# A change to a kernel

A Trainium2 kernel in Tile. Each change is traced through the code before it is run; then its result is given, and at the end why.

## The inputs

From the reference program:

~~~python
D_MODEL = 1024
BATCH = 1
SEQ = 2048
DEPTH = 1
CTX_LEN = 256
GRID_W = 64
RET_HEADS = 4
RET_DK = 128
RET_DV = 128
RET_CHUNK = 128
RET_W = RET_HEADS * RET_DV
RET_SCALE = RET_DK ** -0.5
ATT_HEADS = 8
ATT_KV_HEADS = 2
ATT_GROUP = ATT_HEADS // ATT_KV_HEADS
ATT_HD = 64
ATT_W = ATT_HEADS * ATT_HD
ATT_SCALE = ATT_HD ** -0.5
Q_BLOCK = 128
MIX_W = RET_W + ATT_W
D_FF = 4 * D_MODEL
ROPE_BASE = 10000.0
EPS = 1e-6
RQ_OFF = 0
RK_OFF = RQ_OFF + RET_HEADS * RET_DK
RV_OFF = RK_OFF + RET_HEADS * RET_DK
RG_OFF = RV_OFF + RET_W
AQ_OFF = RG_OFF + RET_W
AK_OFF = AQ_OFF + ATT_W
AV_OFF = AK_OFF + ATT_KV_HEADS * ATT_HD
D_IN = AV_OFF + ATT_KV_HEADS * ATT_HD
SPLIT_IDX = [RK_OFF, RV_OFF, RG_OFF, AQ_OFF, AK_OFF, AV_OFF]
kernel_name = "hybrid_retention_gqa_dit_layer"
_drawn_inputs = setup_inputs
def setup_inputs(seed: int = 0) -> dict:
    key = jax.random.key(seed)
    ks = jax.random.split(key, 17)
    f32 = jnp.float32
    nrm = lambda k, shape, s: jax.random.normal(k, shape, f32) * s
    base_rate = -(5.0 + jnp.arange(RET_HEADS, dtype=f32)) * np.float32(np.log(2.0))
    return {
        "x": nrm(ks[0], (BATCH, SEQ, D_MODEL), 1.0),
        "c": nrm(ks[1], (BATCH, D_MODEL), 1.0),
        "ctx": nrm(ks[2], (BATCH, CTX_LEN, D_MODEL), 1.0),
        "c_ctx": nrm(ks[3], (D_MODEL,), 1.0),
        "w_mod": nrm(ks[4], (DEPTH, D_MODEL, 6 * D_MODEL), 0.01),
        "b_mod": nrm(ks[5], (DEPTH, 6 * D_MODEL), 0.02),
        "norm1_g": 1.0 + nrm(ks[6], (DEPTH, D_MODEL), 0.02),
        "norm2_g": 1.0 + nrm(ks[7], (DEPTH, D_MODEL), 0.02),
        "w_in": nrm(ks[8], (DEPTH, D_MODEL, D_IN), D_MODEL ** -0.5),
        "w_out": nrm(ks[9], (DEPTH, MIX_W, D_MODEL), MIX_W ** -0.5),
        "ret_log_rate": base_rate[None, None, :] + nrm(ks[10], (DEPTH, 2, RET_HEADS), 0.05),
        "ret_gn_g": 1.0 + nrm(ks[11], (DEPTH, RET_W), 0.02),
        "q_norm_g": 1.0 + nrm(ks[12], (DEPTH, ATT_HD), 0.02),
        "k_norm_g": 1.0 + nrm(ks[13], (DEPTH, ATT_HD), 0.02),
        "w_ff1": nrm(ks[14], (DEPTH, D_MODEL, D_FF), D_MODEL ** -0.5),
        "w_ff2": nrm(ks[15], (DEPTH, D_FF, D_MODEL), D_FF ** -0.5),
        "final_norm_g": 1.0 + nrm(ks[16], (D_MODEL,), 0.02),
    }
def setup_inputs(seed=0):
    import zlib
    import numpy as np
    out = dict(_drawn_inputs(seed))
    spreads = {}
    factors = {'ctx': 4.538,
     'c_ctx': 7.475,
     'norm1_g': 8.0,
     'norm2_g': 8.0,
     'ret_gn_g': 8.0,
     'q_norm_g': 8.0,
     'k_norm_g': 8.0,
     'final_norm_g': 2.86}
    for name, (base, spread) in spreads.items():
        noise = np.random.default_rng([zlib.crc32(name.encode()), seed]).standard_normal(out[name].shape)
        drawn = base * np.exp(spread * noise) if base else spread * noise
        out[name] = jnp.asarray(drawn.astype(out[name].dtype))
    for name, factor in factors.items():
        out[name] = (out[name] * factor).astype(out[name].dtype)
    return out
~~~

## The kernel

This version passes the check below. Parts that the changes do not touch are left out, as marked.

~~~python
import math
from contextlib import ExitStack
import numpy as np
import concourse.bass as bass
import concourse.tile as tile
from concourse import mybir
from concourse._compat import with_exitstack
from concourse.masks import make_identity
F32 = mybir.dt.float32
F32R = mybir.dt.float32r
F16 = mybir.dt.float16
BF16 = mybir.dt.bfloat16
I32 = mybir.dt.int32
AF = mybir.ActivationFunctionType
ALU = mybir.AluOpType
AX = mybir.AxisListType
PSUM = bass.MemoryType.PSUM
DRAM = bass.MemoryType.DRAM
P = 128
D = 1024
KT = D // P
SEQ = 2048
CTX = 256
NT = SEQ // P
NC = CTX // P
NK = NT + NC
H = 4
CH = 128
HD = 64
DFF = 4096
EPS = 1e-6
RSC = 128.0 ** -0.5
PSHIFT = 8
VW = 2 * HD + 1
POOL_PAIRS = (1, 4, 7)
C_RQ, C_RK, C_RV, C_RG, C_AQ, C_AKV = 0, 512, 1024, 1536, 2048, 2560
def f32(ap):
    return ap.bitcast(F32)
def bc(ap, shape):
    return ap.to_broadcast(shape)
@with_exitstack
def layer_kernel(ctx: ExitStack, tc: tile.TileContext, a: dict, out: bass.AP):
    nc = tc.nc
    mm = nc.tensor.matmul
    const = ctx.enter_context(tc.tile_pool(name="const", bufs=1, reuse_waits="tile"))
    dram = ctx.enter_context(tc.tile_pool(name="dram", bufs=1, space=DRAM))
    ident = const.tile([P, P], F32, name="ident")
    make_identity(nc, ident)
    def split(hi, lo, src, eng=None):
        nc.scalar.activation(hi, src, AF.Copy)
        (eng or nc.vector).tensor_tensor(lo, src, f32(hi), op=ALU.subtract)
    def rsqrt(pool, src, n, scale, tag):
        v = pool.tile([P, n], F32, name=f"rv_{tag}", tag=f"rv_{tag}")
        y = pool.tile([P, n], F32, name=f"ry_{tag}", tag=f"ry_{tag}")
        z = pool.tile([P, n], F32, name=f"rz_{tag}", tag=f"rz_{tag}")
# ... lines 56 to 65 left out
    def scratch(name, n, shape):
        return [dram.tile(shape, F32, name=f"{name}{i}", tag=f"{name}{i}") for i in range(n)]
# ... lines 68 to 73 left out
    av_d = dram.tile([P, 2, NK, HD], F32, name="av", tag="av")
    ret_d = scratch("ret", NT, [P, 512])
    att_d = scratch("att", NT, [P, 512])
    vm_d = dram.tile([P], F32, name="vm", tag="vm")
    h2_d = scratch("h2", NT, [P, KT, P])
    x1_d = scratch("x1", NT, [P, D])
    mod_d = [dram.tile([2, 2048], F32, name=f"mod{r}", tag=f"mod{r}") for r in range(3)]
    a1 = const.tile([P, 2, KT], F32, name="a1")
    s1 = const.tile([P, 2, KT], F32, name="s1")
    a2 = const.tile([P, KT], F32, name="a2")
    s2 = const.tile([P, KT], F32, name="s2")
    keep = ctx.enter_context(ExitStack())
    kp = keep.enter_context(tc.tile_pool(name="kp", bufs=1, reuse_waits="tile"))
    ks = kp.tile([P, 2, NK * P], F32R, name="ks")
    wv = kp.tile([P, 2, NK, VW + 1], F16, name="wv")
    inv = kp.tile([P, 1], F32, name="inv")
    dT, tf, tb = (kp.tile([P, 4, P], F32, name=n) for n in ("dT", "tf", "tb"))
    kd = kp.tile([P, 2, 4], F32, name="kd")
    cd = kp.tile([P, 2, 4], F32, name="cd")
    with ExitStack() as st:
        xp = st.enter_context(tc.tile_pool(name="xp", bufs=4, reuse_waits="tile"))
        tp = st.enter_context(tc.tile_pool(name="tp", bufs=2, reuse_waits="tile"))
        hp = st.enter_context(tc.tile_pool(name="hp", bufs=6, reuse_waits="tile"))
        wp = st.enter_context(tc.tile_pool(name="wp", bufs=6, reuse_waits="tile"))
        sg = st.enter_context(tc.tile_pool(name="sg", bufs=3, reuse_waits="tile"))
        op = st.enter_context(tc.tile_pool(name="op", bufs=2, reuse_waits="tile"))
        sm = st.enter_context(tc.tile_pool(name="sm", bufs=3, reuse_waits="tile"))
        one = st.enter_context(tc.tile_pool(name="one", bufs=1, reuse_waits="tile"))
        psM = st.enter_context(tc.tile_pool(name="psM", bufs=1, space=PSUM, reuse_waits="tile"))
        psT = st.enter_context(tc.tile_pool(name="psT", bufs=2, space=PSUM, reuse_waits="tile"))
        psO = st.enter_context(tc.tile_pool(name="psO", bufs=5, space=PSUM, reuse_waits="tile"))
        cc = one.tile([P, KT, 2], F32, name="cc")
        nc.sync.dma_start(cc, a["cc"])
        cs = one.tile([P, KT, 2], F32, name="cs")
        nc.scalar.activation(cs, cc, AF.Silu)
        cst = one.tile([P, KT, 2, 16], F32, name="cst")
        nc.vector.tensor_copy(cst, bc(cs.unsqueeze(3), [P, KT, 2, 16]))
        n1 = one.tile([P, KT], F32, name="n1")
        n2 = one.tile([P, KT], F32, name="n2")
        nc.sync.dma_start(n1, a["n1"])
        nc.sync.dma_start(n2, a["n2"])
        def modulation(r):
            b = one.tile([P, 512], F32, name=f"mb{r}", tag="mb")
            ps = psM.tile([P, 512], F32, name=f"mps{r}", tag="mps")
# ... lines 118 to 120 left out
            for kt in range(KT):
                for j2 in range(2):
                    w = sg.tile([P, 2, 512], F32, name="wst", tag="wst", bufs=4)
# ... lines 124 to 143 left out
        def columns(rows, name):
            n = sum(r.shape[0] for r in rows)
            t = one.tile([32, P], F32, name=f"cr_{name}", tag="cr")
            at = 0
            for r in rows:
                nc.scalar.dma_start(t[at : at + r.shape[0], :], r)
                at += r.shape[0]
            ps = psM.tile([P, 512], F32, name=f"cp_{name}", tag="mps")
            nc.tensor.transpose(ps[:, :n], t[:n, :], ident[:n, :n])
            return ps
        GROUPS = [[("c", 0), ("c", 1)] + [("l", i) for i in range(4)]]
        GROUPS += [[("l", i) for i in range(4, 10)], [("l", i) for i in range(10, 16)]]
        def load_x(tiles):
            res = []
            ss = sm.tile([P, 6], F32, name="ss", tag="ss")
            for n, (kind, i) in enumerate(tiles):
                x = xp.tile([P, D], F32, name=f"x_{kind}{i}", tag="x", bufs=6)
                src = a["ctx"] if kind == "c" else a["x"]
                nc.sync.dma_start(x, src[0, i * P : (i + 1) * P, :])
                junk = tp.tile([P, D], BF16, name="junk", tag="junk", bufs=1)
# ... lines 164 to 169 left out
        def make_h(tiles, xs):
            hs = []
            for (kind, i), x in zip(tiles, xs):
                c = 1 if kind == "c" else 0
                hi = hp.tile([P, KT, P], F32R, name=f"hi_{kind}{i}", tag="hhi")
                lo = hp.tile([P, KT, P], F32R, name=f"lo_{kind}{i}", tag="hlo")
                for q in range(2):
                    k0 = q * 4
                    ps = psT.tile([P, 4, P], F32, name="psx", tag="psx")
                    for k in range(4):
                        nc.tensor.transpose(ps[:, k, :], x[:, (k0 + k) * P : (k0 + k + 1) * P], ident)
                    t = tp.tile([P, 4, P], F32, name="t", tag="t")
# ... lines 182 to 190 left out
        def load_w(col, width):
            res = []
            for k in range(0, KT, 2):
                w = sg.tile([P, 2, 512], F32, name="wst", tag="wst", bufs=4)
                src = a["w_in"][0, k * P : (k + 2) * P, col : col + width]
                nc.sync.dma_start(w[:, :, :width], src.rearrange("(k p) n -> p k n", p=P))
                hi = wp.tile([P, 2, 512], F32R, name="whi", tag="whi")
                lo = wp.tile([P, 2, 512], F32R, name="wlo", tag="wlo")
                split(hi[:, :, :width], lo[:, :, :width], w[:, :, :width])
                res.append((hi, lo))
            return res
        g2 = one.tile([P, 2, 2, HD], F32, name="g2")
        nc.scalar.dma_start(g2.rearrange("p a b c -> p (a b c)"), a["qkg"].partition_broadcast(P))
        gnb = one.tile([P, 512], F32, name="gnb")
        nc.scalar.dma_start(gnb, a["ret_gn_g"][0].partition_broadcast(P))
        def rope(dst, x, c, s, h, d, add_eng):
            hd = d // 2
            t1 = op.tile([P, 512], F32, name="t1", tag="t1")
            t2 = op.tile([P, 512], F32, name="t2", tag="t2")
# ... lines 210 to 219 left out
        def head_norm(x, ps, h, tag):
            sq = tp.tile([P, 512], F32, name="sq", tag="junk", bufs=1)
            v = sq[:, : h * HD]
            nc.scalar.activation(v, ps, AF.Square)
            ss = sm.tile([P, h], F32, name=f"hs_{tag}", tag=f"hs_{tag}")
            nc.vector.tensor_reduce(ss, v.rearrange("p (h d) -> p h d", h=h), axis=AX.X, op=ALU.add)
            return rsqrt(sm, ss, h, 1.0 / HD, tag)
        def att_tables(i):
            b = op.tile([P, 2, HD], F32, name="atb", tag="atb")
            nc.scalar.dma_start(b, a["att_cs"][i * P : (i + 1) * P])
            t = op.tile([P, 2, 2, HD], F32, name="att", tag="att")
            nc.gpsimd.tensor_tensor(t, g2, bc(b.unsqueeze(1), [P, 2, 2, HD]), op=ALU.mult)
            return t
        def ret_tables(i):
            b = op.tile([P, 2, P], F32, name="rtb", tag="rtb")
            nc.scalar.dma_start(b, a["ret_cs"][i * P : (i + 1) * P])
            return b
        later = []
        def post(col, kind, i, ps):
            row = i if kind == "c" else i + NC
            if col == C_RQ or col == C_RK:
                x = op.tile([P, 512], F32, name="xs", tag="xs")
# ... lines 242 to 246 left out
                y = op.tile([P, 512], F32, name="ys", tag="ys")
# ... lines 248 to 258 left out
                def turn(y=y, dst=qt_d[i] if col == C_RQ else kt_d[i]):
                    pt = psT.tile([P, 4, P], F32, name="psx", tag="psx")
                    for h in range(H):
                        nc.tensor.transpose(pt[:, h], y[:, h * P : (h + 1) * P], ident)
                    z = op.tile([P, 4, P], F32, name="zs", tag="xs")
                    nc.scalar.activation(z, pt, AF.Copy)
                    nc.sync.dma_start(dst.rearrange("p (h t) -> p h t", h=H), z)
                later.append(turn)
            elif col == C_RV:
                x = op.tile([P, 512], F32, name="xs", tag="xs")
                nc.scalar.activation(x, ps, AF.Copy)
                nc.sync.dma_start(rv_d[row], x)
            elif col == C_RG:
                x = op.tile([P, 512], F32, name="xs", tag="xs")
                nc.scalar.activation(x, ps, AF.Silu)
                y = op.tile([P, 512], F32, name="ys", tag="ys")
                nc.gpsimd.tensor_tensor(y, x, gnb, op=ALU.mult)
                nc.sync.dma_start(rg_d[i], y)
            elif col == C_AQ:
                x = op.tile([P, 512], F32, name="xs", tag="xs")
# ... lines 279 to 282 left out
                y = op.tile([P, 512], F32, name="ys", tag="ys")
# ... lines 284 to 286 left out
                def turn(y=y):
                    pt = psT.tile([P, 4, P], F32, name="psx", tag="psx")
                    for j in range(4):
                        nc.tensor.transpose(pt[:, j], y[:, j * P : (j + 1) * P], ident)
                    qh = op.tile([P, 4, P], F32R, name="qh", tag="t1")
                    nc.scalar.activation(qh, pt, AF.Copy)
                    ql = op.tile([P, 4, P], F32, name="ql", tag="t2")
                    nc.vector.tensor_tensor(ql, pt, f32(qh), op=ALU.subtract)
                    nc.sync.dma_start(aq_d[i][:, 0], f32(qh))
                    nc.sync.dma_start(aq_d[i][:, 1], ql)
                later.append(turn)
            else:
                x = op.tile([P, 512], F32, name="xs", tag="xs")
# ... lines 300 to 303 left out
                kn = op.tile([P, 2, 2, HD], F32, name="kn", tag="kn")
# ... lines 305 to 311 left out
                kh = op.tile([P, 2, HD], F32R, name="kh", tag="kh")
                nc.scalar.activation(kh, y3, AF.Copy)
                nc.vector.tensor_tensor(kn[:, :, 1], y3, f32(kh), op=ALU.subtract)
                def turn(kn=kn):
                    pt = psT.tile([P, 4, P], F32, name="psx", tag="psx")
                    for g in range(2):
                        nc.tensor.transpose(pt[:, g], kn[:, g].rearrange("p a b -> p (a b)"), ident)
                    nc.vector.tensor_copy(ks[:, :, row * P : (row + 1) * P], pt[:, :2])
                later.append(turn)
        def value_parts():
            x = {}
            def load():
                nc.vector.memset(wv[:, :, :, HD : HD + 1], 1.0)
                for i in range(3):
                    x[i] = xp.tile([P, 2, 6, HD], F32, name="vn", tag="x", bufs=6)
                    nc.sync.dma_start(x[i], av_d[:, :, 6 * i : 6 * i + 6])
            def greatest():
                m = sm.tile([P, 4], F32, name="vm", tag="vm", bufs=1)
                for i in range(3):
                    v = x[i].rearrange("p g k d -> p (g k d)")
                    nc.vector.tensor_reduce(
                        m[:, i : i + 1], v, axis=AX.X, op=ALU.max, apply_absolute_value=True
                    )
                nc.vector.tensor_reduce(m[:, 3:], m[:, :3], axis=AX.X, op=ALU.max)
                nc.sync.dma_start(vm_d, m[:, 3:])
                x["m"] = xp.tile([P, P], F32, name="vma", tag="x", bufs=6)
                nc.sync.dma_start(x["m"], vm_d.partition_broadcast(P))
            def scale():
                e = sm.tile([P, 1], F32, name="ve", tag="ve", bufs=1)
                nc.vector.tensor_reduce(e, x["m"], axis=AX.X, op=ALU.max)
                nc.vector.tensor_scalar_max(e, e, 1e-30)
                nc.vector.tensor_single_scalar(e.bitcast(I32), e.bitcast(I32), 0x7F800000, op=ALU.bitwise_and)
                x["s"] = sm.tile([P, 1], F32, name="vsc", tag="vsc", bufs=1)
                nc.vector.reciprocal(x["s"], e)
                nc.vector.tensor_scalar_mul(x["s"], x["s"], 8192.0)
                nc.vector.tensor_scalar_mul(inv, e, 2.0**-13)
            def parts(i):
                w, v = wv[:, :, 6 * i : 6 * i + 6], x[i]
                nc.vector.tensor_scalar_mul(v, v, x["s"])
                nc.scalar.activation(w[:, :, :, :HD], v, AF.Copy)
                nc.vector.tensor_tensor(w[:, :, :, HD + 1 : VW], v, w[:, :, :, :HD], op=ALU.subtract)
            return [load, greatest, scale] + [lambda i=i: parts(i) for i in range(3)]
        def decay_tables():
            x = {}
            def load():
                x["rel"] = xp.tile([P, 4, P], F32, name="rel", tag="x", bufs=6)
                nc.sync.dma_start(x["rel"], a["rel"])
                w = x["w"] = xp.tile([P, D], F32, name="dw", tag="x", bufs=6)
                nc.sync.dma_start(w[:, :8], a["ret_log_rate"][0].rearrange("a b -> (a b)").partition_broadcast(P))
                nc.sync.dma_start(w[:, 8:10], a["pos"])
# ... lines 362 to 382 left out
            def tables(h):
                rel, lg = x["rel"], x["lg"]
                tmp = x["w"][:, 128 * (h + 1) : 128 * (h + 2)]
                nc.vector.tensor_scalar_mul(tmp, rel[:, 0], lg[:, h : h + 1])
                nc.vector.scalar_tensor_tensor(
                    tmp, rel[:, 1], lg[:, 4 + h : 5 + h], tmp, op0=ALU.mult, op1=ALU.add
                )
                nc.scalar.activation(dT[:, h], tmp, AF.Exp)
                nc.vector.tensor_tensor(dT[:, h], dT[:, h], ident, op=ALU.add)
                nc.scalar.activation(tf[:, h], rel[:, 2], AF.Exp, scale=lg[:, h : h + 1])
                nc.scalar.activation(tb[:, h], rel[:, 3], AF.Exp, scale=lg[:, 4 + h : 5 + h])
            def rest():
                lg, pos = x["lg"], x["w"][:, 8:10]
                nc.scalar.activation(kd[:, 0], lg[:, 0:4], AF.Exp, scale=pos[:, 0:1])
                nc.scalar.activation(kd[:, 1], lg[:, 4:8], AF.Exp, scale=pos[:, 1:2])
                nc.scalar.activation(cd.rearrange("p a b -> p (a b)"), lg, AF.Exp, scale=128.0)
            return [load, rates] + [lambda h=h: tables(h) for h in range(4)] + [rest]
        CHUNKS = [(C_AKV, 256), (C_AQ, 512), (C_RK, 512), (C_RV, 512), (C_RQ, 512), (C_RG, 512)]
        PLAN = [CHUNKS] * 3
# ... lines 402 to 413 left out
        for n, (g, c) in enumerate(todo):
# ... lines 415 to 427 left out
            for m, ((kind, i), (hi, lo)) in enumerate(zip(GROUPS[g], hs)):
                if not (kind == "c" and col in (C_RQ, C_RG, C_AQ)):
                    ps = psO.tile([P, 512], F32, name="pso", tag="pso")
# ... lines 431 to 460 left out
    with ExitStack() as st:
        qp = st.enter_context(tc.tile_pool(name="qp", bufs=3, reuse_waits="tile"))
        sm = st.enter_context(tc.tile_pool(name="sm2", bufs=4, reuse_waits="tile"))
        op = st.enter_context(tc.tile_pool(name="op2", bufs=2, reuse_waits="tile"))
        vp = st.enter_context(tc.tile_pool(name="vp", bufs=1, reuse_waits="tile"))
        pp = st.enter_context(tc.tile_pool(name="pp", bufs=3, reuse_waits="tile"))
        psX = st.enter_context(tc.tile_pool(name="psX", bufs=1, space=PSUM, reuse_waits="tile"))
        psS = st.enter_context(tc.tile_pool(name="psS", bufs=2, space=PSUM, reuse_waits="tile"))
        psV = st.enter_context(tc.tile_pool(name="psV", bufs=1, space=PSUM, reuse_waits="tile"))
        ks2 = vp.tile([P, 2, NK * P], F32R, name="ks2")
        unit = vp.tile([P, 1], F32, name="unit")
        nc.vector.tensor_tensor(unit, ident[:, 64:65], ident[:, 96:97], op=ALU.add)
        shift = vp.tile([P, 1], F32, name="shift")
        nc.vector.memset(shift, PSHIFT * math.log(2.0))
        zeros = vp.tile([P, P], F16, name="zeros")
        nc.vector.memset(zeros, 0.0)
        mts = [vp.tile([P, 4, P], F32, name=f"mt{i}") for i in range(2)]
        for mt in mts:
            nc.gpsimd.memset(mt, 0.0)
        def more_keys(g, i):
            s = slice(i * 768, (i + 1) * 768)
            nc.scalar.activation(ks2[:64, g, s], f32(ks[:64, g, s]), AF.Copy)
            nc.vector.tensor_copy(ks2[64:, g, s], bc(unit[64:], [64, 768]))
        def bank(i, shape=(P, 4, P)):
            return psX.tile(list(shape), F32, name=f"bank{i}", tag=f"bank{i}")
        class Group:
            def __init__(self, t, g):
                self.t, self.g = t, g
                self.p, self.hi, self.lo, self.s = {}, {}, {}, {}
            def load(self):
                self.q = qp.tile([P, 2, 4, P], F32, name="q32", tag="q32", bufs=1)
                for e in range(2):
                    src = aq_d[self.t][64 * e : 64 * e + 64, :, 2 * self.g : 2 * self.g + 2]
                    q = self.q.rearrange("p x (j e) t -> p x j e t", e=2)
                    nc.sync.dma_start(q[:64, :, :, e], src)
                    nc.sync.dma_start(q[64:, 0, :, e], src[:, 0])
            def convert(self):
                self.qr = qp.tile([P, 2, 4, P], F32R, name="qr", tag="qr")
                nc.scalar.activation(self.qr[:, 0], self.q[:, 0], AF.Copy)
                nc.scalar.activation(self.qr[:64, 1], self.q[:64, 1], AF.Copy)
                self.nm = sm.tile([P, 2, 2, 5], F32, name="nm", tag="nm")
            def piece(self, i):
                self.m = psS.tile([P, 512], F32, name="mp", tag="mp")
                h, r = i // 9 * 2, i % 9
                if r < 8:
                    k = ks[:, self.g, r % 4 * 512 : (r % 4 + 1) * 512]
                    mm(self.m, self.qr[:, 0, h + r // 4], k, start=True, stop=True)
                else:
                    for e in range(2):
                        k = ks[:, self.g, 2048:]
                        mm(self.m[:, 256 * e : 256 * e + 256], self.qr[:, 0, h + e], k, start=True, stop=True)
                self.pieces = getattr(self, "pieces", {})
                self.pieces[i] = self.m
            def maximum(self, i):
                h, r = i // 9, i % 9
                m = self.pieces.pop(i)
                if r < 8:
                    src, dst = m, self.nm[:, h, r // 4, r % 4 : r % 4 + 1]
                else:
                    src, dst = m.rearrange("p (e k) -> p e k", e=2), self.nm[:, h, :, 4]
                nc.vector.tensor_reduce(dst, src, axis=AX.X, op=ALU.max, negate=True)
            def least(self, mt):
                self.mt = mt
                nm = self.nm.rearrange("p a b c -> p (a b) c")
                for c in (64, 96):
                    nc.vector.tensor_reduce(mt[:, :, c], nm, axis=AX.X, op=ALU.min)
            def turn(self):
                self.m = psS.tile([P, 512], F32, name="mp", tag="mp")
                for h in range(4):
                    nc.tensor.transpose(self.m[:, h * P : (h + 1) * P], self.mt[:, h], ident)
            def rows(self):
                m = self.m.rearrange("p (h t) -> p h t", h=4)
                nc.scalar.activation(self.qr[64:, 1], m[64:], AF.Copy)
            def rows2(self):
                m = self.m.rearrange("p (h t) -> p h t", h=4)
                nc.vector.tensor_tensor(self.qr[96:, 1], m[96:], f32(self.qr[96:, 1]), op=ALU.subtract)
            def scores(self, kt):
                ps = self.s[kt] = psS.tile([P, 512], F32, name="st", tag="st")
                k = slice(kt * P, (kt + 1) * P)
                q = self.qr.rearrange("p x h t -> p x (h t)")
                mm(ps, ks[:, self.g, k], q[:, 0], start=True, stop=False)
                mm(ps, ks2[:, self.g, k], q[:, 1], start=False, stop=True)
            def exp(self, kt):
                if kt % 2 == 0:
                    self.p[kt // 2] = pp.tile([P, 2, 512], F32, name="p32", tag="p32")
                nc.scalar.activation(self.p[kt // 2][:, kt % 2], self.s.pop(kt), AF.Exp, bias=shift)
            def cast(self, j):
                hi = self.hi[j] = pp.tile([P, 2, 512], F16, name="phi", tag="phi")
                nc.scalar.activation(hi, self.p[j], AF.Copy)
            def low(self, j):
                lo = self.lo[j] = pp.tile([P, 2, 512], F16, name="plo", tag="plo")
                eng = nc.gpsimd if j in POOL_PAIRS else nc.vector
                eng.tensor_tensor(lo, self.p.pop(j), self.hi[j], op=ALU.subtract)
            def values(self, j):
                if j == 0:
                    self.o = [psV.tile([P, 2, VW], F32, name=f"o{b}", tag=f"o{b}") for b in range(2)]
# ... lines 557 to 559 left out
                for i in range(2):
                    v = wv[:, self.g, 2 * j + i]
                    for h in range(4):
                        o = self.o[h // 2][:, h % 2]
                        c = slice(h * P, (h + 1) * P)
                        last = 2 * j + i == NK - 1 and h % 2 == 1
                        mm(o[:, : HD + 1], lo[:, i, c], v[:, : HD + 1], start=False, stop=False)
                        mm(o, hi[:, i, c], v[:, :VW], start=False, stop=last)
            def evacuate(self):
                self.so = op.tile([P, 4, VW], F32, name="so", tag="so")
                nc.scalar.activation(self.so[:, :2], self.o[0], AF.Copy)
                nc.scalar.activation(self.so[:, 2:], self.o[1], AF.Copy)
            def invert(self):
                self.r = sm.tile([P, 4], F32, name="r", tag="r")
                nc.vector.reciprocal(self.r, self.so[:, :, HD])
                nc.vector.tensor_scalar_mul(self.r, self.r, inv)
            def combine(self):
                at = self.at = op.tile([P, 4, HD], F32, name="at", tag="at")
                nc.gpsimd.tensor_tensor(at, self.so[:, :, :HD], self.so[:, :, HD + 1 :], op=ALU.add)
                nc.gpsimd.tensor_tensor(at, at, bc(self.r.unsqueeze(2), [P, 4, HD]), op=ALU.mult)
            def store(self):
                dst = att_d[self.t][:, 4 * HD * self.g : 4 * HD * (self.g + 1)]
                nc.sync.dma_start(dst, self.at.rearrange("p h d -> p (h d)"))
        order = [(t, g) for t in range(NT - 1, -1, -1) for g in range(2)]
        events = {}
        def on(k, phase, fn, *args):
            events.setdefault((k, phase), []).append((fn, args))
        def run(k, phase):
            for fn, args in events.pop((k, phase), ()):
                fn(*args)
        chain = []
        def link():
            if chain:
                chain.pop(0)()
        def rsqrt_chain(src, n, scale, tag):
            v, y, z = (sm.tile([P, n], F32, name=f"c{x}_{tag}", tag=f"c{x}_{tag}") for x in "vyz")
# ... lines 596 to 601 left out
            for _ in range(3):
                chain.append(lambda: nc.vector.tensor_mul(z, y, y))
                chain.append(lambda: stt(z, z, -0.5, v, op0=ALU.mult, op1=ALU.mult))
                chain.append(lambda: stt(y, z, 1.5, y, op0=ALU.add, op1=ALU.mult))
            return y
        LAG = 21
        def attention():
            gs = [Group(*o) for o in order]
            for n, g in enumerate(gs):
                k = NK * n
                on(k - 14, "dma", g.load)
                on(k - 5, "late", g.convert)
                for i in range(NK):
                    on(k + i, "piece", g.piece, i)
                    on(k + i + 1, "maximum", g.maximum, i)
                on(k + NK, "chain", g.least, mts[n % 2])
                on(k + NK + 1, "piece", g.turn)
                on(k + NK + 2, "cast", g.rows)
                on(k + NK + 2, "low", g.rows2)
                k += LAG
                for i in range(NK):
                    on(k + i, "scores", g.scores, i)
                    on(k + i + 1, "exp", g.exp, i)
                for j in range(NK // 2):
                    on(k + 2 * j + 3, "cast", g.cast, j)
                    on(k + 2 * j + 4, "low", g.low, j)
                    on(k + 2 * j + 6, "values", g.values, j)
                k += NK + 5
                on(k, "cast", g.evacuate)
                on(k + 1, "chain", g.invert)
                on(k + 2, "late", g.combine)
                on(k + 3, "dma", g.store)
            return NK * len(gs) + LAG + 8
        RF = 9
        pools = {}
        def ret_load(src, tag, bufs=1):
            t = pools["ret"].tile([P, 4, P], F32, name=tag, tag=tag, bufs=bufs)
            nc.sync.dma_start(t.rearrange("p h d -> p (h d)"), src)
            return t
        def retention(k0):
            x = {}
            def take(c, *what):
                for w in what:
                    src = {"qt": qt_d, "kt": kt_d, "gate": rg_d, "rk": rk_d, "rv": rv_d}[w][c]
                    x[w, c] = ret_load(src, "o" + w, {"rk": 3, "rv": 3, "gate": 1}.get(w, 2))
            def new(w, c, bufs=1):
                x[w, c] = pools["ret"].tile([P, 4, P], F32, name=w, tag="o" + w, bufs=bufs)
                return x[w, c]
            def weigh(d, c):
                k = bc(kd[:, d].unsqueeze(2), [P, 4, P])
                nc.gpsimd.tensor_tensor(new("kw", c, 2), x["rk", c], k, op=ALU.mult)
            def product(c, b, hs):
                if 0 in hs:
                    x["ps", c] = bank(b)
                for h in hs:
                    mm(x["ps", c][:, h], x["kw", c][:, h], x["rv", c][:, h], start=True, stop=True)
            def update(d, c, old, to, tag):
                t = x[to] = pools["ret"].tile([P, 4, P], F32, name="state", tag=tag, bufs=2 if tag == "sb" else 1)
                ps = x.pop(("ps", c))
                if old is None:
                    nc.scalar.activation(t, ps, AF.Copy)
                    return
                for h in range(4):
                    nc.vector.scalar_tensor_tensor(
                        t[:, h], x[old][:, h], cd[:, d, h : h + 1], ps[:, h], op0=ALU.mult, op1=ALU.add
                    )
            def decay(c, w, table):
                nc.gpsimd.tensor_tensor(new(w, c, 2), x["qt", c], table, op=ALU.mult)
            def score(c, hs):
                if 0 in hs:
                    x["ps", c] = bank(0)
                for h in hs:
                    mm(x["ps", c][:, h], x["kt", c][:, h], x["qt", c][:, h], start=True, stop=True)
            def mask(c):
                nc.vector.tensor_tensor(new("at", c), x.pop(("ps", c)), dT, op=ALU.mult)
            def head(c, h):
                if h == 0:
                    x["po", c] = bank(1)
                ps = x["po", c]
                mm(ps[:, h], x["qf", c][:, h], x["f", c][:, h], start=True, stop=False)
                mm(ps[:, h], x["qb", c][:, h], x["b", c][:, h], start=False, stop=False)
                mm(ps[:, h], x["at", c][:, h], x["rv", c + NC][:, h], start=False, stop=True)
            def ocopy(c):
                nc.scalar.activation(new("o", c, 2), x.pop(("po", c)), AF.Copy)
            def stats(c, hs):
                if 0 in hs:
                    x["st", c] = sm.tile([P, 4, 6], F32, name="bn", tag="bn")
                    x["mv", c] = sm.tile([P, 4, 2], F32, name="mv", tag="mv")
                for h in hs:
                    nc.vector.bn_stats(x["st", c][:, h], x["o", c][:, h])
                for h in hs:
                    nc.vector.bn_aggr(x["mv", c][:, h], x["st", c][:, h])
            def root(c):
                mv = x["mv", c]
                r = x["r", c] = rsqrt_chain(mv[:, :, 1], 4, 1.0, "gn")
                mr = x["mr", c] = sm.tile([P, 4], F32, name="mr", tag="mr")
                chain.append(
                    lambda: nc.vector.scalar_tensor_tensor(mr, mv[:, :, 0], -1.0, r, op0=ALU.mult, op1=ALU.mult)
                )
            def norm(c):
                o, r, mr = x["o", c], x["r", c], x["mr", c]
                for h in range(4):
                    nc.gpsimd.tensor_scalar(
                        o[:, h], o[:, h], r[:, h : h + 1], mr[:, h : h + 1], op0=ALU.mult, op1=ALU.add
                    )
            def gated(c):
                o = x["o", c]
                nc.gpsimd.tensor_tensor(o, o, x["gate", c], op=ALU.mult)
            def store(c):
                nc.sync.dma_start(ret_d[c], x["o", c].rearrange("p h d -> p (h d)"))
            SF = 2
            todo = [(0, c) for c in range(NK - 1)] + [(1, 1), (1, 0)]
            for n, (d, c) in enumerate(todo):
                k = k0 + SF * n
                on(k - 5, "dma", take, c, "rk", "rv")
                on(k - 2, "late", weigh, d, c)
                on(k, "pe", product, c, n % 2, (0, 1))
                on(k + 1, "pe", product, c, n % 2, (2, 3))
                if d == 0:
                    old, to, tag = None if c == 0 else ("f", c - 2), ("f", c - 1), f"sf{c}"
                else:
                    old, to, tag = None if c == 1 else ("b", NT), ("b", NT - 1 + c), "sb"
                on(k + 2, "early", update, d, c, old, to, tag)
            k0 += SF * len(todo) + 2
            for n in range(NT):
                c, k = NT - 1 - n, k0 + RF * n
                on(k - 9, "dma", take, c, "qt", "kt")
                on(k - 3, "late", decay, c, "qf", tf)
                on(k - 6, "dma", take, c + NC, "rk", "rv")
                on(k - 2, "late", decay, c, "qb", tb)
                on(k, "pe", score, c, (0, 1))
                on(k + 1, "pe", score, c, (2, 3))
                on(k + 2, "late", mask, c)
                for h in range(4):
                    on(k + 5 + h, "pe", head, c, h)
                if c > 0:
                    on(k - 1, "late", weigh, 1, c + NC)
                    on(k + 3, "pe", product, c + NC, 0, (0, 1))
                    on(k + 4, "pe", product, c + NC, 0, (2, 3))
                    on(k + 5, "late", update, 1, c + NC, ("b", c), ("b", c - 1), "sb")
                on(k + 9, "late", ocopy, c)
                on(k + 10, "dma", take, c, "gate")
                on(k + 10, "late", stats, c, (0, 1))
                on(k + 11, "late", stats, c, (2, 3))
                on(k + 11, "late", root, c)
                on(k + 17, "late", norm, c)
                on(k + 18, "late", gated, c)
                on(k + 18, "dma", store, c)
            return k0 + RF * NT + 11
        OF = 24
        PLACES = (0, 1, 2, 4, 5, 6, 8, 9, 11, 12, 13, 15, 16, 17, 19, 20)
        def output_weights(k0):
            w_ = {}
            def start():
                wo = pools["wo"]
                pools["whi"] = wo.tile([P, KT, D], F32R, name="wohi")
                pools["wlo"] = wo.tile([P, KT, D], F32R, name="wolo")
                for n in range(2):
                    w_["g1", n] = wo.tile([P, 512], F32, name="g1b", tag="u", bufs=2)
                    nc.sync.dma_start(w_["g1", n], mod_d[1][0, n * 512 : (n + 1) * 512].partition_broadcast(P))
            def fetch(k, n):
                w_[k, n] = pools["wo"].tile([P, 512], F32, name="wos", tag="wos", bufs=7)
                nc.sync.dma_start(w_[k, n], a["w_out"][0, k * P : (k + 1) * P, n * 512 : (n + 1) * 512])
            def gate(k, n):
                nc.gpsimd.tensor_tensor(w_[k, n], w_[k, n], w_["g1", n], op=ALU.mult)
            def part(k, n, i):
                c = slice(n * 512, (n + 1) * 512)
                hi, lo = pools["whi"][:, k, c], pools["wlo"][:, k, c]
                if i == 0:
                    nc.scalar.activation(hi, w_[k, n], AF.Copy)
                else:
                    nc.vector.tensor_tensor(lo, w_[k, n], f32(hi), op=ALU.subtract)
            on(k0, "begin", start)
            for i in range(2 * KT):
                k, piece = k0 + i, (i % KT, i // KT)
                on(k, "dma", fetch, *piece)
                on(k + 4, "late", gate, *piece)
                on(k + 5, "late", part, *piece, 0)
                on(k + 6, "late", part, *piece, 1)
            return k0 + 14
        def output_tile(t, k):
            y = {}
            def fetch(w, src):
                y[w] = pools["wo"].tile([P, 512], F32, name="m" + w, tag="m" + w)
                nc.sync.dma_start(y[w], src[t])
            def fetch_x():
                y["x"] = pools["wo"].tile([P, D], F32, name="xr", tag="xr", bufs=2)
                nc.sync.dma_start(y["x"], a["x"][0, t * P : (t + 1) * P, :])
            def transpose(w):
                y["ps"] = bank(1)
                for q in range(4):
                    nc.tensor.transpose(y["ps"][:, q], y[w][:, q * P : (q + 1) * P], ident)
            def part(w, i):
                if i == 0:
                    y[w, 0] = pools["wo"].tile([P, 4, P], F32R, name=f"{w}hi", tag=f"{w}hi")
                    y[w, 1] = pools["wo"].tile([P, 4, P], F32R, name=f"{w}lo", tag=f"{w}lo")
                    nc.scalar.activation(y[w, 0], y["ps"], AF.Copy)
                else:
                    nc.vector.tensor_tensor(y[w, 1], y["ps"], f32(y[w, 0]), op=ALU.subtract)
            def product(n, k):
                c = slice(n * 512, (n + 1) * 512)
                if k == 0:
                    y["acc"] = bank(0, (P, 512))
                w = "ra"[k // 4]
                hi, lo = y[w, 0][:, k % 4], y[w, 1][:, k % 4]
                wh, wl = pools["whi"][:, k, c], pools["wlo"][:, k, c]
                mm(y["acc"], hi, wh, start=k == 0, stop=False)
                mm(y["acc"], hi, wl, start=False, stop=False)
                mm(y["acc"], lo, wh, start=False, stop=k == KT - 1)
            def add(n):
                c = slice(n * 512, (n + 1) * 512)
                nc.vector.tensor_tensor(y["x"][:, c], y["acc"], y["x"][:, c], op=ALU.add)
            def squares():
                y["ss"] = sm.tile([P, 2], F32, name="ss", tag="ss")
                for n in range(2):
                    junk = pools["wo"].tile([P, 512], F32, name="junk", tag="u", bufs=2)
                    nc.scalar.activation(
                        junk, y["x"][:, n * 512 : (n + 1) * 512], AF.Square, accum_out=y["ss"][:, n : n + 1]
                    )
            def store_x():
                nc.sync.dma_start(x1_d[t], y["x"])
            def root():
                ss = y["ss"]
                chain.append(lambda: nc.vector.tensor_tensor(ss[:, :1], ss[:, :1], ss[:, 1:], op=ALU.add))
                y["r"] = rsqrt_chain(ss[:, :1], 1, 1.0 / D, "f")
            def norm():
                nc.gpsimd.tensor_scalar(y["x"], y["x"], y["r"], 1.0, op0=ALU.mult, op1=ALU.mult)
            def transpose_x(q):
                y["ps"] = bank(1)
                for i in range(4):
                    nc.tensor.transpose(y["ps"][:, i], y["x"][:, (4 * q + i) * P : (4 * q + i + 1) * P], ident)
            def modulate(q):
                s = slice(4 * q, 4 * q + 4)
                u = y["u", q] = pools["wo"].tile([P, 4, P], F32, name="u", tag="u", bufs=2)
                nc.vector.tensor_tensor(u, y["ps"], bc(a2[:, s].unsqueeze(2), [P, 4, P]), op=ALU.mult)
            def shift_(q):
                s = slice(4 * q, 4 * q + 4)
                u = y["u", q]
                nc.gpsimd.tensor_tensor(u, u, bc(s2[:, s].unsqueeze(2), [P, 4, P]), op=ALU.add)
            def store_h(q):
                nc.sync.dma_start(h2_d[t][:, 4 * q : 4 * q + 4], y["u", q])
            on(k - 14, "dma", fetch, "r", ret_d)
            on(k - 9, "pe", transpose, "r")
            on(k - 8, "cast", part, "r", 0)
            on(k - 8, "late", part, "r", 1)
            on(k - 11, "dma", fetch, "a", att_d)
            on(k - 5, "pe", transpose, "a")
            on(k - 3, "cast", part, "a", 0)
            on(k - 3, "late", part, "a", 1)
            on(k, "dma", fetch_x)
            for j, at in enumerate(PLACES):
                on(k + at, "pe", product, j // 8, j % 8)
            on(k + 10, "early", add, 0)
            on(k + 21, "early", add, 1)
            on(k + 21, "late", squares)
            on(k + 22, "dma", store_x)
            on(k + 22, "late", root)
            on(k + 26, "late", norm)
            for q in range(2):
                on(k + 27 + 4 * q, "pe", transpose_x, q)
                on(k + 28 + 4 * q, "early", modulate, q)
                on(k + 28 + 4 * q, "late", shift_, q)
                on(k + 29 + 4 * q, "dma", store_h, q)
            return k + 34
        side = ExitStack()
        pools["ret"] = side.enter_context(tc.tile_pool(name="rp", bufs=1, reuse_waits="tile"))
        for g in range(2):
            for i in range(3):
                on(2 + 9 * g + 3 * i, "late", more_keys, g, i)
        last = attention()
        end = retention(6)
        def swap():
            side.close()
            pools["wo"] = side.enter_context(tc.tile_pool(name="wo", bufs=1, reuse_waits="tile"))
        on(end, "begin", swap)
        k = output_weights(end)
        for n, t in enumerate(range(NT - 1, -1, -1)):
            k = max(k, 2 * NK * n + 79)
            last = max(last, output_tile(t, k))
            k += OF
        PHASES = ("begin", "scores", "piece", "maximum", "early", "exp", "cast", "low", "chain", "pe", "values")
        PHASES += ("late", "dma")
        with tc.manual_schedule():
            for k in range(min(events)[0], last + 1):
                for phase in PHASES:
                    run(k, phase)
                    if phase in ("maximum", "early", "low", "late"):
                        link()
        assert not events and not chain
        side.close()
    keep.close()
    with ExitStack() as st:
        sg = st.enter_context(tc.tile_pool(name="fs", bufs=3))
        wp = st.enter_context(tc.tile_pool(name="fw", bufs=6))
        w2p = st.enter_context(tc.tile_pool(name="fw2", bufs=3))
        rp = st.enter_context(tc.tile_pool(name="fr", bufs=2))
        hp = st.enter_context(tc.tile_pool(name="fh", bufs=1))
        up = st.enter_context(tc.tile_pool(name="fu", bufs=6))
        ap_ = st.enter_context(tc.tile_pool(name="fa", bufs=8))
        xp = st.enter_context(tc.tile_pool(name="fx", bufs=2))
        sm = st.enter_context(tc.tile_pool(name="fsm", bufs=2))
        one = st.enter_context(tc.tile_pool(name="f1", bufs=1))
        ps1 = st.enter_context(tc.tile_pool(name="fp1", bufs=4, space=PSUM))
        ps2 = st.enter_context(tc.tile_pool(name="fp2", bufs=4, space=PSUM))
        g2b = one.tile([P, D], F32, name="g2b")
        nc.sync.dma_start(g2b, mod_d[2][0, 1024:2048].partition_broadcast(P))
        fgb = one.tile([P, D], F32, name="fgb")
        nc.sync.dma_start(fgb, a["final_norm_g"].partition_broadcast(P))
        FB = 256
        NB = DFF // FB
        def weights(b):
            r1, r2 = [], []
            for k in range(0, KT, 2):
                w = sg.tile([P, 2, FB], F32, name="w1s", tag="ws")
                src = a["w_ff1"][0, k * P : (k + 2) * P, b * FB : (b + 1) * FB]
                nc.sync.dma_start(w, src.rearrange("(k p) n -> p k n", p=P))
                hi = wp.tile([P, 2, FB], F32R, name="w1hi", tag="w1hi")
                lo = wp.tile([P, 2, FB], F32R, name="w1lo", tag="w1lo")
                split(hi, lo, w)
                r1.append((hi, lo))
            for f in range(FB // P):
                hi = w2p.tile([P, D], F32R, name="w2hi", tag="w2hi")
                lo = w2p.tile([P, D], F32R, name="w2lo", tag="w2lo")
                for n in range(2):
                    c = slice(n * 512, (n + 1) * 512)
                    w = sg.tile([P, 512], F32, name="w2s", tag="ws")
# ... lines 928 to 930 left out
                r2.append((hi, lo))
            return r1, r2
        def make_h2(order):
            res = []
            for tg in range(2):
                hi = hp.tile([P, KT, 512], F32R, name="h2hi", tag=f"h2hi{tg}")
                lo = hp.tile([P, KT, 512], F32R, name="h2lo", tag=f"h2lo{tg}")
                res.append((hi, lo))
                for j in range(4):
                    for q in range(2):
                        u = rp.tile([P, 4, P], F32, name="u", tag="u", bufs=4)
                        nc.sync.dma_start(u, h2_d[order[tg * 4 + j]][:, 4 * q : 4 * q + 4])
                        s = (slice(4 * q, 4 * q + 4), slice(j * P, (j + 1) * P))
                        split(hi[:, s[0], s[1]], lo[:, s[0], s[1]], u)
            return res
        def up_proj(h2, w1):
            us = {}
            for f in range(FB // P):
                for tg in range(2):
                    ps = ps1.tile([P, 512], F32, name="pu", tag="pu")
# ... lines 951 to 956 left out
                    r = rp.tile([P, 512], F32, name="r", tag="r")
                    nc.scalar.activation(r, ps, AF.Relu)
                    uh = up.tile([P, 512], F32R, name="uh", tag="uh")
                    ul = up.tile([P, 512], F32R, name="ul", tag="ul")
                    q = rp.tile([P, 512], F32, name="q", tag="q")
                    nc.gpsimd.tensor_tensor(q, r, r, op=ALU.mult)
                    split(uh, ul, q)
                    us[f, tg] = (uh, ul)
            return us
        def finish(t, acc):
            x = xp.tile([P, D], F32, name="junk", tag="junk")
            ss = sm.tile([P, 1], F32, name="ss", tag="ss")
            nc.scalar.activation(x, acc, AF.Square, accum_out=ss)
            r = rsqrt(sm, ss, 1, 1.0 / D, "f")
            nc.vector.scalar_tensor_tensor(acc, acc, r, fgb, op0=ALU.mult, op1=ALU.mult)
            nc.sync.dma_start(out[0, t * P : (t + 1) * P, :], acc)
# ... lines 973 to 975 left out
        for hf, order in enumerate(halves):
            accs = []
            for t in order:
                accs.append(ap_.tile([P, D], F32, name="acc", tag="acc"))
                nc.sync.dma_start(accs[-1], x1_d[t])
            for b in range(NB):
# ... lines 982 to 987 left out
                for m, t in enumerate(order):
                    for n in range(2):
                        c = slice(n * 512, (n + 1) * 512)
                        ps = ps2.tile([P, 512], F32, name="pd", tag="pd")
# ... lines 992 to 1000 left out
def _constants():
    f = np.float32
    t = np.arange(SEQ, dtype=f)
    def freqs(n):
        return (np.float32(10000.0) ** (-np.arange(n, dtype=f) / f(n))).astype(f)
# ... lines 1006 to 1009 left out
    col = np.tile(np.arange(64, dtype=f), SEQ // 64)
# ... lines 1011 to 1019 left out
def kernel(**inputs):
# ... lines 1021 to 1023 left out
    def cols(v):
        return np.ascontiguousarray(v.reshape(KT, P).T)
# ... lines 1026 to 1039 left out
    aps = {
        k: nc.dram_tensor(f"in_{k}", v.shape, mybir.dt.from_np(v.dtype), kind="ExternalInput").ap()
        for k, v in arrays.items()
    }
    out = nc.dram_tensor("out_0", (1, SEQ, D), F32, kind="ExternalOutput").ap()
# ... lines 1045 to 1049 left out
~~~

## The check

Each version is built for the chip and then run in the instruction-level simulator with its race detector on. The run must end, and the outputs must be finite and agree with the reference within bounds. A version can fail by a data race, a semaphore race, a deadlock, NaN or inf, wrong values, a read of memory that it has not written, or a refusal by the build. The simulator fills memory that was never written with NaN and refuses most reads of bytes that still belong to an earlier tile. Tile gives a tile its slot at its first write; tiles of one tag take their slots in the order in which the code first writes them, while other ready work may be reordered; a deadlock over slots is found when the kernel is built.

## Change 1, to the kernel above

~~~diff
--- before.py
+++ after.py
@@ -604,7 +604,7 @@
                 chain.append(lambda: stt(z, z, -0.5, v, op0=ALU.mult, op1=ALU.mult))
                 chain.append(lambda: stt(y, z, 1.5, y, op0=ALU.add, op1=ALU.mult))
             return y
-        LAG = 21
+        LAG = 22
         def attention():
             gs = [Group(*o) for o in order]
             for n, g in enumerate(gs):
@@ -617,7 +617,7 @@
                 on(k + NK, "chain", g.least, mts[n % 2])
                 on(k + NK + 1, "piece", g.turn)
                 on(k + NK + 2, "cast", g.rows)
-                on(k + NK + 2, "low", g.rows2)
+                on(k + NK + 3, "early", g.rows2)
                 k += LAG
                 for i in range(NK):
                     on(k + i, "scores", g.scores, i)
@@ -740,14 +740,14 @@
                     on(k + 4, "pe", product, c + NC, 0, (2, 3))
                     on(k + 5, "late", update, 1, c + NC, ("b", c), ("b", c - 1), "sb")
                 on(k + 9, "late", ocopy, c)
-                on(k + 10, "dma", take, c, "gate")
+                on(k + 12, "dma", take, c, "gate")
                 on(k + 10, "late", stats, c, (0, 1))
                 on(k + 11, "late", stats, c, (2, 3))
                 on(k + 11, "late", root, c)
-                on(k + 17, "late", norm, c)
-                on(k + 18, "late", gated, c)
-                on(k + 18, "dma", store, c)
-            return k0 + RF * NT + 11
+                on(k + 19, "late", norm, c)
+                on(k + 20, "late", gated, c)
+                on(k + 20, "dma", store, c)
+            return k0 + RF * NT + 13
         OF = 24
         PLACES = (0, 1, 2, 4, 5, 6, 8, 9, 11, 12, 13, 15, 16, 17, 19, 20)
         def output_weights(k0):
@@ -843,11 +843,11 @@
             on(k - 14, "dma", fetch, "r", ret_d)
             on(k - 9, "pe", transpose, "r")
             on(k - 8, "cast", part, "r", 0)
-            on(k - 8, "late", part, "r", 1)
+            on(k - 7, "early", part, "r", 1)
             on(k - 11, "dma", fetch, "a", att_d)
             on(k - 5, "pe", transpose, "a")
             on(k - 3, "cast", part, "a", 0)
-            on(k - 3, "late", part, "a", 1)
+            on(k - 2, "early", part, "a", 1)
             on(k, "dma", fetch_x)
             for j, at in enumerate(PLACES):
                 on(k + at, "pe", product, j // 8, j % 8)
~~~

### Trace

1. The diff, hunk by hunk.
 - `LAG` 21 to 22: every scores/exp/cast/low/values/evacuate/store step of each group moves one step later; tags "st", "p32", "phi", "plo", "o0/o1", "qr", "so".
 - `rows2` from (k+NK+2, "low") to (k+NK+3, "early"): reads the "mp" PSUM tile of `turn`, writes `qr[96:,1]`.
 - Retention: gate load k+10 to k+12, `norm` k+17 to k+19, `gated`/`store` k+18 to k+20, return value +11 to +13; tags "ogate", "oo".
 - `output_tile`: `part("r",1)` from (k-8,"late") to (k-7,"early"), `part("a",1)` from (k-3,"late") to (k-2,"early"); both read PSUM tag "bank1" on the vector engine.

2. Is `rows2` still ahead of its consumer? Scores of kt=0 run at k+22 in phase "scores"; `rows2` runs at k+21 in "early". The second matmul reads `self.qr[:, 1]` after that write, in code order and by a tracked dependency. For group 0 these are steps 22 and 21. Closed by `LAG = 22`.

3. Slots under the longer lag. "qr" has 3 buffers: group n converts at k-5, last scores read is k+22+17 = k+39, and group n+3 converts at k+49. "q32" is untouched. `evacuate` is at k+22+18+5 = k+45 in "cast", and the next group's `values(0)` at k+18+22+6 = k+46 in "values". Group 2n+1 stores at 18(2n+1)+22+23+3 = 36n+66 in "dma"; output tile n fetches attention no sooner than 36n+79-11 = 36n+68. These close.

4. The "mp" tag has two slots. For one group with start k, the allocation order is: next piece 0 at k+18, `turn` at k+19 (registered first), next piece 1 at k+19, piece 2 at k+20. Readers on the vector engine are maximum(0) at k+19, maximum(1) at k+20, maximum(2) at k+21 in "maximum", and now `rows2` at k+21 in "early", after "maximum" in `PHASES`. Question: does piece 2 wait for `rows2`? If slots rotate, piece 2 takes `turn`'s slot, maximum(2) waits for piece 2, and `rows2` stands behind maximum(2): a cycle. If a freed slot is picked, piece 2 may take piece 1's slot after maximum(1), and nothing locks. The printed lines do not settle which, so this stays possible only.

5. Retention tail. Gate, one buffer: loaded at k+12, read by `gated` at k+20 "late"; the next chunk loads at k+9+12 = k+21. Tag "oo", two buffers: `ocopy` at k+9, store at k+20, reused by the chunk two later at k+27. Chain values: `root` at k+11 queues links, and `norm` is now later than before. Last chunk: k0 = 6+2*19+2 = 46, k = 46+135 = 181, store at 201; the function returns 46+144+13 = 203, and `swap` is at 203 "begin". This closes. The return was 201 before.

6. Knock-on: `output_weights(203)` returns 217 (215 before). The loop uses `k = max(k, 2 * NK * n + 79)` and adds 24. Tile n=0: 217. Tile n=11: 217+264 = 481, against 36*11+79 = 475. Tile n=12: max(505, 511) = 511. Tile 13: max(535, 547) = 547. So the gaps are 24, then one of 30 (481 to 511), then 36. Before the change tile 11 was at 479 and that gap was 32.

7. Bank 1 at gap 24: the earlier tile's `transpose_x` falls at k+3 and k+7 of the later tile, with modulates at k+4 and k+8. The later tile's `transpose("r")` at k-9 is read by k-7, and `transpose("a")` at k-5 is read by k-2. All disjoint. First trips close.

8. Bank 1 at gap 36: `transpose_x(0)` at k-9 precedes `transpose("r")` at k-9 (registered first), modulate at k-8 "early", `part("r",1)` at k-7 "early". Then `transpose_x(1)` and `transpose("a")` at k-5, modulate at k-4, part at k-2. The vector order matches the bank order. Closed.

9. Bank 1 at the gap of 30, tile 11 (481) and tile 12 (511):
 - 506 "pe": tile 12 `transpose("a")` takes bank1.
 - 508 "cast": `part("a",0)` reads it on ScalarE.
 - 508 "pe": tile 11 `transpose_x(0)` asks for bank1 (481+27).
 - 509 "early": tile 11 `modulate(0)` (481+28), reading the `transpose_x(0)` result.
 - 509 "early": tile 12 `part("a",1)` (511-2), reading the `transpose("a")` result.
 `psX` has `bufs=1`, so there is only one slot for "bank1" and no allocator choice. `transpose_x(0)` cannot write until `part("a",1)` has read.

10. Which of the two at (509, "early") is emitted first? `events.setdefault((k, phase), []).append(...)` keeps registration order, and `output_tile` for n=11 is called before n=12. So `modulate(0)` comes first, on `nc.vector`, followed by `part("a",1)`, also on `nc.vector`. The Trainium skill's PSUM page states that the VectorE queue is strict FIFO. Cycle: `modulate(0)` waits for `transpose_x(0)`; that waits for bank1's release by `part("a",1)`; that stands behind `modulate(0)`. The block is under `tc.manual_schedule()`, whose name and hand-placed phases point to keeping emitted order.

11. Was this absent before? With the old numbers, tile 11 was at 479 and tile 12 at 511: `transpose_x(0)` at 506 "pe" came ahead of `transpose("a")` at 506, modulate at 507 "early", part at 508 "late". No inversion. Both the two-step shift and the move to "early" bring about step 9: with part at 508 "late" it would still precede `modulate` at 509.

12. Weighing. Step 9 rests on a single-slot tag and a fixed list order; step 4 is the same kind of fault, met earlier, but depends on the allocator. No data ordering is lost, since all waits come from tracked tiles. The remaining doubt is whether the scheduler could move `part("a",1)` ahead of `modulate(0)`. The forecast is a slot cycle found when the kernel is built.

Verdict before the run: it deadlocks (chance of passing: 8 in 100).

### Result

The version deadlocked.

~~~text
DeadlockException: Deadlock detected!
Tile bank1_18964 (needed by I-18965, InstMatmult from kernel.py::832) is waiting for a slot of tag 'bank1' (without tag= or offset=, a tile's tag is its name) of pool 'psX' (bufs=1); all of that tag's slots are held by bank1_18918.
If the tiles on a line above must be live at the same time, raise bufs= for their tag or give some of them another tag.
  line 1045, in kernel: with tile.TileContext(nc, schedule_with_timeline_sim=True) as tc:
~~~

## Trying a fix

Step 9 of the trace found this fault. Line 832 is the transpose in `transpose_x`, for tile 11 at 508; `bank1_18918` is tile 12's `transpose("a")` result. `part("a", 1)` must precede `modulate(0)` on VectorE, which the "maximum" phase at `k - 2` supplies while keeping the later step.

~~~diff
--- before.py
+++ after.py
@@ -848,5 +848,5 @@
             on(k - 5, "pe", transpose, "a")
             on(k - 3, "cast", part, "a", 0)
-            on(k - 2, "early", part, "a", 1)
+            on(k - 2, "maximum", part, "a", 1)
             on(k, "dma", fetch_x)
             for j, at in enumerate(PLACES):
~~~

At 509 the vector order becomes `maximum`, `part("a", 1)`, then `modulate(0)`. That `maximum` reads the piece emitted at 508, ahead of the blocked `transpose_x(0)`, so nothing circles. At gaps 24 and 36 bank 1 stays in order, and `part("r", 1)` meets no foreign transpose before its read. The "mp" doubt of step 4 recurs for every group and the build reached tile 12 past it. A later fault hidden by this one remains a modest risk. Chance of passing: 88 in 100.

The patched version passed the check.

The run confirms that reading `part("a", 1)` before `modulate(0)` removes the slot cycle, though the patched version was not run on a chip. The message names neither tile 11, tile 12 nor `transpose("a")`; those come from recounting the code. The patch cures the fault and keeps the step `k - 2`, giving up only the "early" phase there. `transpose_x(0)` still waits at 508 for a read placed at 509. No other printed place needs mending.

## Why change 1 failed

The deciding rule is that of the slots: a tag with one slot hands it over in the order of the first writes, so where the emitted order is kept, one engine's readers of successive tiles must be emitted in that same order. Within one step and phase, `events` keeps registration order, which here is tile order and not the order of the transposes.

Before the change the gap was 32: tiles 479 and 511 both transposed at 506, with `transpose_x(0)` registered first and read first.

On a chip. The build stops while the instructions are being ordered, so no program exists and nothing reaches a chip.

The trace in hindsight. Steps 6, 9 and 10 decided it, and their numbers recount.

Step 10 partly guessed what `tc.manual_schedule()` does; the deadlock, and the pass once only the phase of `part("a", 1)` moved, support it. Step 11's case of `part` at 508 "late" was not run.

Step 4's doubt about the "mp" slots is settled for the builder: the patched version keeps `rows2` at (k+NK+3, "early") and builds. Steps 7 and 8 are supported too, since gaps 24 and 36 remain, with the second part of "a" read one phase earlier.

To carry over. When a change moves the start of work placed by a `max` of a running step and a fixed bound, recompute every gap, the transition gap included, and for each single-slot tag compare the order of allocation with the order in which one engine's readers are emitted.
